# A change to a kernel

A Trainium2 kernel in Tile for eight cores. Each change is traced through the code before it is run; then its result is given, and at the end why.

## The inputs

From the reference program:

~~~python
D_MODEL = 2048
BATCH = 1
SEQ = 256
DEPTH = 1
DN_HEADS = 16
DN_DK = 128
DN_DV = 128
DN_CONV = 4
DN_CHUNK = 64
DN_QK = DN_HEADS * DN_DK
DN_V = DN_HEADS * DN_DV
DA_HEADS = 16
DA_HEAD_DIM = 64
DA_V_DIM = 2 * DA_HEAD_DIM
DA_QK = DA_HEADS * 2 * DA_HEAD_DIM
DA_V = DA_HEADS * DA_V_DIM
Q_BLOCK = 128
D_FF = -(-8 * D_MODEL // (3 * 256)) * 256
DEEPNORM_ALPHA = (2 * DEPTH) ** 0.25
DEEPNORM_BETA = (8 * DEPTH) ** -0.25
LN_EPS = 1e-5
RMS_EPS = 1e-6
IN_SIZES = (DN_QK, DN_QK, DN_V, DN_V, DN_HEADS, DN_HEADS, DA_QK, DA_QK, DA_V, D_MODEL, D_MODEL)
D_IN = sum(IN_SIZES)
kernel_name = 'hybrid_gdn_diffattn_alibi_deepnorm'
_drawn_inputs = setup_float32
def setup_float32(seed: int = 0) -> dict:
    key = jax.random.key(0)
    ks = jax.random.split(key, 16)
    f32 = jnp.float32
    bounds = _partition_bounds()
    def dense(k, shape, fan_in, gain=1.0):
        return jax.random.normal(k, shape, f32) * (gain * fan_in ** -0.5)
    col_scale = np.ones((D_IN,), np.float32)
    col_scale[bounds[2]:bounds[3]] = DEEPNORM_BETA
    col_scale[bounds[8]:bounds[9]] = DEEPNORM_BETA
    x = jax.random.normal(ks[0], (BATCH, SEQ, D_MODEL), f32)
    w_in = dense(ks[1], (DEPTH, D_MODEL, D_IN), D_MODEL) * jnp.asarray(col_scale)
    conv_w = dense(ks[2], (DEPTH, DN_CONV, 2 * DN_QK + DN_V), DN_CONV)
    a_log = jnp.log(jax.random.uniform(ks[3], (DEPTH, DN_HEADS), f32, 1.0, 16.0))
    dt = jnp.exp(jax.random.uniform(ks[4], (DEPTH, DN_HEADS), f32, math.log(1e-3), math.log(1e-1)))
    dt_bias = dt + jnp.log(-jnp.expm1(-dt))
    dn_norm_w = 1.0 + 0.02 * jax.random.normal(ks[5], (DEPTH, DN_DV), f32)
    da_lambda = 0.1 * jax.random.normal(ks[6], (DEPTH, 4, DA_HEAD_DIM), f32)
    da_norm_w = 1.0 + 0.02 * jax.random.normal(ks[7], (DEPTH, DA_V_DIM), f32)
    w_branch_a = dense(ks[8], (DEPTH, DN_V, D_MODEL), DN_V, DEEPNORM_BETA)
    w_branch_b = dense(ks[9], (DEPTH, DA_V, D_MODEL), DA_V, DEEPNORM_BETA)
    w_out = dense(ks[10], (DEPTH, D_MODEL, D_MODEL), D_MODEL, DEEPNORM_BETA)
    ln_g = 1.0 + 0.02 * jax.random.normal(ks[11], (DEPTH, 2, D_MODEL), f32)
    ln_b = 0.02 * jax.random.normal(ks[12], (DEPTH, 2, D_MODEL), f32)
    w_gate = dense(ks[13], (DEPTH, D_MODEL, D_FF), D_MODEL, DEEPNORM_BETA)
    w_up = dense(ks[14], (DEPTH, D_MODEL, D_FF), D_MODEL, DEEPNORM_BETA)
    w_down = dense(ks[15], (DEPTH, D_FF, D_MODEL), D_FF, DEEPNORM_BETA)
    return {'x': x, 'w_in': w_in, 'conv_w': conv_w, 'a_log': a_log, 'dt_bias': dt_bias,
            'dn_norm_w': dn_norm_w, 'da_lambda': da_lambda, 'da_norm_w': da_norm_w,
            'w_branch_a': w_branch_a, 'w_branch_b': w_branch_b, 'w_out': w_out,
            'ln_g': ln_g, 'ln_b': ln_b, 'w_gate': w_gate, 'w_up': w_up, 'w_down': w_down}
def setup_float32(seed=0):
    import zlib
    import numpy as np
    out = dict(_drawn_inputs(seed))
    spreads = {}
    factors = {'a_log': 3.048, 'dn_norm_w': 8.0, 'da_lambda': 3.354, 'da_norm_w': 8.0}
    for name, (base, spread) in spreads.items():
        noise = np.random.default_rng([zlib.crc32(name.encode()), seed]).standard_normal(out[name].shape)
        drawn = base * np.exp(spread * noise) if base else spread * noise
        out[name] = __import__('jax').numpy.asarray(drawn.astype(out[name].dtype))
    for name, factor in factors.items():
        out[name] = (out[name] * factor).astype(out[name].dtype)
    return out
def setup_inputs():
    return {k: jnp.asarray(v).astype(jnp.bfloat16) for k, v in setup_float32(0).items()}
~~~

## The kernel

This version passes the check below. Parts that the changes do not touch are left out, as marked.

~~~python
import ml_dtypes
import numpy as np
import concourse.bass as bass
from concourse import mybir
F32 = mybir.dt.float32
BF = mybir.dt.bfloat16
AF = mybir.ActivationFunctionType
OP = mybir.AluOpType
AX = mybir.AxisListType
ALPHA = 2.0 ** 0.25
RMS_EPS = 1e-6
LN_EPS = 1e-5
SQS = (128 * RMS_EPS * 2.0 ** 13) ** 0.5
SYNC = mybir.DependencyInfo(mybir.DependencyClass.Sync, mybir.DependencyReason.DATA)
ALL = ("core_a", "core_b", "hbm")
DQ, DK, DV, DZ, DB, DA_, AQ, AK, AV, GA, GB = (
    0, 2048, 4096, 6144, 8192, 8208, 8224, 10272, 12320, 14368, 16416)
def input_shard_spec():
    return {
        "a_log": (None, ALL),
        "dt_bias": (None, ALL),
        "w_branch_a": (None, None, ALL),
        "w_branch_b": (None, None, ALL),
        "w_out": (None, None, ALL),
        "w_gate": (None, None, ALL),
        "w_up": (None, None, ALL),
        "w_down": (None, ALL, None),
    }
def _consts():
    i = np.arange(128)
    same = (i[:, None] // 64) == (i[None, :] // 64)
# ... lines 32 to 60 left out
class Plan:
    def __init__(self):
        self.free = {"P": 0.0, "V": 0.0, "S": 0.0, "G": 0.0}
        self.ev, self.chains, self.cur, self.held = {}, [], None, {}
    def add(self, pri, gen, scope=None):
        self.chains.append({"pri": pri, "gen": gen, "t": 0.0, "last": None, "ev": [], "lock": None, "scope": scope})
    def op(self, eng, cost):
        c = self.cur
        if c is None:
            return
        start = max(self.free[eng], c["t"] + (0.2 if c["last"] not in (None, eng) else 0.0))
        self.free[eng] = c["t"] = start + cost
        c["last"] = eng
    def done(self, name, lag=0.0):
        self.ev[name] = (self.cur["t"] if self.cur else 0.0) + lag
    def side(self):
        return _Side(self)
    def release(self, name):
        self.held[name] -= 1
    def ready(self, c):
        if any(e not in self.ev for e in c["ev"]):
            return None
        if c["lock"] and self.held.get(c["lock"][0], 0) >= c["lock"][1]:
            return None
        t = c["t"] + (0.2 if c["last"] not in (None, "P") else 0.0)
        return max([t] + [self.ev[e] for e in c["ev"]])
# ... lines 87 to 127 left out
    def __init__(self, plan):
        self.p = plan
    def __enter__(self):
        self.save = (self.p.cur["t"], self.p.cur["last"])
    def __exit__(self, *a):
        self.p.cur["t"], self.p.cur["last"] = self.save
class Eng:
    def __init__(self, real, key, plan):
        self._a = (real, key, plan)
    def __getattr__(self, name):
        real, key, plan = self._a
# ... lines 139 to 149 left out
                fast = all(x.dtype == BF and x.tensor.name.split("_")[0] not in ("acc", "op", "dn") for x in aps)
# ... lines 151 to 163 left out
def kernel(tc, ins, outs):
    nc = tc.nc
    plan = Plan()
    V, S, G, T = (Eng(e, k, plan) for e, k in ((nc.vector, "V"), (nc.scalar, "S"), (nc.gpsimd, "G"), (nc.tensor, "P")))
# ... lines 168 to 172 left out
    ET = mybir.EngineType
    with tc.sbuf_pool(name="sb", bufs=1) as sb, tc.psum_pool(name="ps", bufs=1) as pp:
        def t_(name, shape, dt=BF, tag=None, bufs=1):
            if tag is None:
                return sb.tile(shape, dt, name=name)
            return sb.tile(shape, dt, name=name, tag=tag, bufs=bufs)
        def d_(name, shape, dt=BF, tag=None, bufs=1):
            if tag is None:
                return dnp.tile(shape, dt, name=name)
            return dnp.tile(shape, dt, name=name, tag=tag, bufs=bufs)
        late = []
        def l_(name, shape, dt=BF, tag=None, bufs=1):
            if tag is None:
                return late[0].tile(shape, dt, name=name)
            return late[0].tile(shape, dt, name=name, tag=tag, bufs=bufs)
        cnt = [0]
        def ps(tag, shape, dt=F32):
            cnt[0] += 1
            return pp.tile(shape, dt, name=f"{tag}_{cnt[0]}", tag=tag, bufs={"acc": 2, "op": 2, "dn": 4}[tag])
# ... lines 192 to 201 left out
        def ld(out, in_, us, name=None, eng=None, gap=0):
            d = (eng or nc.sync).dma_start(out=out, in_=in_)
            if gap and len(loads) >= gap:
                tc.add_manual_dep(d.ins, loads[-gap].ins.name, SYNC, reason="pace weight loads")
            loads.append(d)
            clock[0] += us
            if name:
                plan.ev[name] = clock[0] + 2.1
        cb = t_("cb", list(bfp.shape))
        C = {k: cb[:, o:o + n] for k, (o, n) in off.items()}
        dn_scope = tc.sbuf_pool(name="dnp", bufs=1)
        dnp = dn_scope.__enter__()
        xr = dnp.tile([128, 2, 2048], BF, name="xr", tag="x8", bufs=1)
# ... lines 215 to 225 left out
        def wcol(o):
            return bass.ds(pid * 256 + o, 256)
# ... lines 228 to 238 left out
        wda = t_("wda", [128, 3, 16, 256], tag="W2")
        for i_, nm in enumerate(("aq", "ak", "av")):
            wmid[nm] = wda[:, i_]
        for nm in ("z", "ga", "gb"):
            wmid[nm] = t_("w" + nm, [128, 16, 256])
        for nm, o, q in (("k", DK, 4), ("v", DV, 4), ("aq", AQ, 4), ("ak", AK, 2), ("q", DQ, 4), ("z", DZ, 2), ("av", AV, 2), ("ga", GA, 2), ("gb", GB, 2)):
# ... lines 245 to 250 left out
            if nm == "aq":
                ld(cf[:], cf_d[:, :], 0.6)
                ld(slp[:], sl_d[bass.ds(pid, 1), :].partition_broadcast(128), 0.05, "cf")
                ld(nw[:, 0:1], ins["dn_norm_w"][0, :].unsqueeze(1), 0.05)
                ld(nw[:, 1:2], ins["da_norm_w"][0, :].unsqueeze(1), 0.05)
                ld(lmb[:], ins["da_lambda"][0].rearrange("a d -> d a"), 0.1)
                ld(lnr[0:16, :], ins["ln_g"][0, 0, :].rearrange("(k p) -> k p", p=128), 0.02)
                ld(lnr[16:32, :], ins["ln_b"][0, 0, :].rearrange("(k p) -> k p", p=128), 0.02, "small")
        for nm in ("w_branch_a", "w_branch_b", "w_out"):
            w = wmid[nm] = t_(nm, [128, 16, 256])
# ... lines 261 to 266 left out
        with tc.collective(replica_groups=groups, shared_outs=shared, sems=16) as cc, \
                tc.manual_schedule(engines={ET.PE, ET.DVE, ET.Activation, ET.Pool}):
            sem = iter(cc.sems)
            def gather(name, dst, src, pattern, how="repeat", us=3.4):
                s = next(sem)
                inc = cc.remote_dma_broadcast_einops(dst, src, remote_sem=s, **{how: pattern})
                cc.wait_inc(s, inc, acquire=[dst])
                plan.done(name, us)
            xT = t_("xT", [128, 16, 256])
            xown = t_("xown", [128, 2, 256], F32)
            U = [slice(0, 64), slice(64, 128)]
            ea = t_("ea", [128, 4], F32)
            w4 = d_("w4", [128, 16, 4])
            cw = d_("cw", [128, 6, 4])
            dg_ = d_("dgc", [128, 6, 4, 128])
            sil = d_("sil", [128, 6, 256])
            QKD = d_("QKD", [128, 4, 128])
            hbs = {nm: d_(f"hb{nm}", [128, 2, 260]) for nm in "qkv"}
            for nm in "kvq":
                G.memset(hbs[nm][:, :, 0:4], 0.0)
            G.memset(QKD[:], 0.0)
            S.activation(ea[:, 0:2], ald[:, 0:2], AF.Exp)
            S.activation(ea[:, 2:4], ea[:, 0:2], AF.Softplus)
            def setup():
                for j in range(4):
                    yield f"x{j}"
                    for kk in range(2):
                        p = ps("dn", [128, 2, 2, 128], BF)
                        for a in range(2):
                            k = 4 * j + 2 * kk + a
                            for t in range(2):
                                T.transpose(p[:, a, t, :], xr[:, t, 128 * k:128 * k + 128], C["ident"])
                        k = 4 * j + 2 * kk
                        with plan.side():
                            (V.tensor_copy if kk else S.copy)(xT[:, k:k + 2, :].rearrange("p a (t f) -> p a t f", t=2), p[:])
                            plan.done(f"xT{j}")
                plan.done("xT", 0.7)
            def convw():
                yield ["cw4", "xT0"]
                cwp = ps("dn", [128, 6, 4], BF)
                for s_ in range(3):
                    for h in range(2):
                        T.transpose(cwp[:, 2 * s_ + h, :], cw4[:, s_, 128 * h:128 * h + 128], C["ident"][0:4, 0:4])
                V.tensor_copy(cw[:], cwp[:])
                yield "xT"
                V.tensor_scalar(xown[:], xT[:, bass.ds(pidv * 2, 2), :], ALPHA, None, OP.mult)
                for s_ in (1, 2, 0):
                    for h in range(2):
                        i_ = 2 * s_ + h
                        V.tensor_tensor(dg_[:, i_], C["ident"].unsqueeze(1).to_broadcast([128, 4, 128]), cw[:, i_, :].unsqueeze(2).to_broadcast([128, 4, 128]), OP.mult)
                    plan.done(f"dgc{s_}")
                    if s_ == 1:
                        yield "wba"
                        V.tensor_copy(w4[:, :, 0:2], wba[:, :, bass.ds(pidv * 2, 2)])
                        V.tensor_copy(w4[:, :, 2:4], wba[:, :, bass.ds(pidv * 2 + 16, 2)])
                        plan.done("w4", 0.2)
            def block(nm, p, rows, evs, ts_=slice(0, 256)):
                w = wmid[nm]
                n = 0
                per = len(evs)
                for k0 in range(0, 16, 16 // per):
                    yield evs[k0 * per // 16]
                    for k in range(k0, k0 + 16 // per):
                        for h in range(2):
                            T.matmul(p[:, h, :], w[:, k, 128 * h:128 * h + 128], rows[:, k, ts_], start=(k == 0 and h == 0), stop=(k == 15), skip_group_check=True)
                            n += 1
                            if n % (4 if p.shape[2] == 128 else 2) == 0 and n < 32:
                                yield None
            def conv(s_, nm, pri):
# ... lines 336 to 340 left out
                hb = hbs[nm]
                with plan.side():
                    S.copy(hb[:, 0, 4:260], acc[:, 0, :])
                V.tensor_copy(hb[:, 1, 4:260], acc[:, 1, :])
# ... lines 345 to 348 left out
                cp_ = ps("dn", [128, 2, 256])
# ... lines 350 to 352 left out
                th = d_(f"th{s_}", [128, 2, 256], tag="th", bufs=2)
                S.activation(th[:], cp_[:], AF.Tanh, scale=0.5)
                V.scalar_tensor_tensor(sil[:, 2 * s_:2 * s_ + 2, :], th[:], 1.0, cp_[:], OP.add, OP.mult)
                plan.done("sil" + nm)
            phl = d_("phl", [128, 2, 4])
            nbeta = d_("nbeta", [128, 2, 2], F32)
            Rhl = d_("Rhl", [128, 2, 4, 64])
            Pc = d_("Pc", [128, 2, 4, 2])
            egs = d_("egs", [128, 16], F32)
            DTi = d_("DTi", [128, 4, 64])
            DTs = d_("DTs", [128, 4, 64])
            EGB = d_("EGB", [128, 2, 4, 64])
            def decay():
                yield ["w4", "xT"]
                bap = ps("dn", [128, 2, 4])
                for t in range(2):
                    for k in range(16):
                        T.matmul(bap[:, t, :], xT[:, k, 128 * t:128 * t + 128], w4[:, k, :], start=(k == 0 and t == 0), stop=(k == 15), skip_group_check=True)
                za = d_("za", [128, 2, 2], F32)
                V.tensor_tensor(za[:], bap[:, :, 2:4], ald[:, 2:4].unsqueeze(1).to_broadcast([128, 2, 2]), OP.add)
                sp = d_("sp", [128, 2, 2], F32)
                S.activation(sp[:], za[:], AF.Softplus)
                bt = d_("bt", [128, 2, 2], F32)
                with plan.side():
                    S.activation(bt[:], bap[:, :, 0:2], AF.Tanh, scale=0.5)
                    plan.free["S"] += 1.3
                V.tensor_tensor(sp[:], sp[:], ea[:, 0:2].unsqueeze(1).to_broadcast([128, 2, 2]), OP.mult)
                sp4 = sp[:].rearrange("p t h -> p (t h)")
                V.tensor_copy(phl[:, 0, :], sp4)
                V.tensor_tensor(phl[:, 1, :], sp4, phl[:, 0, :], OP.subtract)
                for i_ in range(2):
                    G.tensor_tensor(Rhl[:, i_], C["tri64"].unsqueeze(1).to_broadcast([128, 4, 64]), phl[:, i_, :].unsqueeze(2).to_broadcast([128, 4, 64]), OP.mult)
                for i_ in range(2):
                    G.tensor_tensor(Pc[:, i_], C["ch"].unsqueeze(1).to_broadcast([128, 4, 2]), phl[:, i_, :].unsqueeze(2).to_broadcast([128, 4, 2]), OP.mult)
                with plan.side():
                    V.tensor_scalar(nbeta[:], bt[:], -0.5, -0.5, OP.mult, OP.add)
                yield None
                dtp = ps("dn", [128, 4, 64])
                for u in range(2):
                    for i_ in range(2):
                        T.matmul(dtp[U[u]], C["sup"][U[u], U[u]], Rhl[U[u], i_], start=i_ == 0, stop=False, skip_group_check=True, tile_position=(64 * u, 64 * u))
                    T.matmul(dtp[U[u]], C["ident"][U[u], U[u]], C["big"][U[u]].unsqueeze(1).to_broadcast([64, 4, 64]), start=False, stop=True, skip_group_check=True, tile_position=(64 * u, 64 * u))
                S.activation(DTi[:], dtp[:], AF.Exp, scale=-1.0)
                G.tensor_tensor(DTs[:], DTi[:], C["id64"].unsqueeze(1).to_broadcast([128, 4, 64]), OP.subtract)
                plan.done("DTs")
                yield None
                gsp = ps("dn", [128, 16])
                for i_ in range(2):
                    T.matmul(gsp[:, 0:4], C["tri"], phl[:, i_, :], start=i_ == 0, stop=i_ == 1, skip_group_check=True)
                    T.matmul(gsp[:, 4:8], C["sup"], phl[:, i_, :], start=False, stop=i_ == 1, skip_group_check=True)
                    T.matmul(gsp[:, 8:16], C["ones"], Pc[:, i_].rearrange("p b c -> p (b c)"), start=False, stop=i_ == 1, skip_group_check=True)
                S.activation(egs[:], gsp[:], AF.Exp, scale=-1.0)
                plan.done("egs")
                yield "silk"
                for u in range(2):
                    gbp = ps("dn", [128, 4, 64])
                    for i_ in range(2):
                        T.matmul(gbp[:], C["ones"][U[u], :], Rhl[U[u], i_], start=i_ == 0, stop=i_ == 1, tile_position=(64 * u, 0))
                    S.activation(EGB[:, u], gbp[:], AF.Exp, scale=-1.0)
                plan.done("EGB")
            def kslice(h, n):
                return sil[:, 2 + h, 64 * n:64 * n + 64]
            def tile8(fn):
                for b in range(4):
                    for u in range(2):
                        fn(b, U[u], u)
            def prod(l_, r_):
                p = ps("dn", [128, 4, 64])
                tile8(lambda b, q, u: T.matmul(p[q, b, :], l_[q, b, :], r_[q, b, :], start=b == 0, stop=True, skip_group_check=True, tile_position=(64 * u, 64 * u)))
                return p
            ks_ = d_("ks_", [128, 3, 4], F32)
            kab = d_("kab", [128, 4], F32)
            hbr = d_("hbr", [128, 4], F32)
            kg = d_("kg", [128, 4, 128])
            kt = d_("kt", [128, 4, 128])
            vt = d_("vt", [128, 4, 128])
            wT = d_("wT", [128, 2, 4, 64])
            xvn = d_("xvn", [128, 4, 128], F32)
            vn = d_("vn", [128, 4, 128])
            bias = d_("bias", [128, 2, 256], F32)
            Sst = [None] + [d_(f"S{n}", [128, 2, 128]) for n in (1, 2, 3)]
            def delta():
                yield ["silk", "DTs"]
                sqk = d_("sqk", [128, 2, 256])
                S.activation(sqk[:], sil[:, 2:4, :], AF.Square)
                yield None
                ksp = ps("dn", [128, 4])
                for t in range(2):
                    for h in range(2):
                        T.matmul(ksp[:, 2 * t + h:2 * t + h + 1], sqk[:, h, 128 * t:128 * t + 128], C["ones"][:, 0:1], start=(t + h == 0), stop=True, skip_group_check=True)
                kkp = ps("dn", [128, 4, 64])
                for t in range(2):
                    for h in range(2):
                        for u in range(2):
                            kk = kslice(h, 2 * t + u)
                            T.matmul(kkp[U[u], 2 * t + h, :], kk, kk, start=(t + h == 0), stop=True, skip_group_check=True, tile_position=(0, 64 * u))
                V.tensor_scalar(ks_[:, 0, :], ksp[:], 4 * RMS_EPS, None, OP.add)
                V.reciprocal(kab[:], ks_[:, 0, :])
                V.tensor_tensor(kab[:], kab[:], nbeta[:].rearrange("p t h -> p (t h)"), OP.mult)
                DTb = d_("DTb", [128, 4, 64])
                V.tensor_tensor(DTb[:], DTs[:], kab[:].unsqueeze(2).to_broadcast([128, 4, 64]), OP.mult)
                NT = d_("NT0", [128, 4, 64], tag="NT", bufs=2)
                V.tensor_tensor(NT[:], kkp[:], DTb[:], OP.mult)
                with plan.side():
                    V.tensor_scalar(hbr[:], kab[:], -0.5, None, OP.mult)
                    G.tensor_tensor(out=ks_[:, 1, :], in0=ks_[:, 0, :], in1=nhalf[:], op=OP.pow)
                    G.tensor_tensor(ks_[:, 2, :], ks_[:, 0, :], ks_[:, 1, :], OP.mult)
                    plan.done("rk")
                yield None
                npp = ps("dn", [128, 4, 64], BF)
                tile8(lambda b, q, u: T.transpose(npp[q, b, :], NT[q, b, :], C["ident"][q, q], tile_position=(64 * u, 64 * u)))
                N = d_("N0", [128, 4, 64], tag="N", bufs=3)
                S.copy(N[:], npp[:])
                XT = d_("XT0", [128, 4, 64], tag="XT", bufs=2)
                with plan.side():
                    V.tensor_tensor(XT[:], NT[:], C["id64"].unsqueeze(1).to_broadcast([128, 4, 64]), OP.add)
                yield None
                for lv in range(1, 7):
# ... lines 471 to 476 left out
                    if lv < 6:
                        N = d_(f"N{lv}", [128, 4, 64], tag="N", bufs=3)
                        with plan.side():
                            S.copy(N[:], n2[:])
                        if lv < 5:
                            NT = d_(f"NT{lv}", [128, 4, 64], tag="NT", bufs=2)
                            V.tensor_copy(NT[:], n2t[:])
                    if lv > 1:
                        XTn = d_(f"XT{lv - 1}", [128, 4, 64], tag="XT", bufs=2)
                        if lv < 6:
                            with plan.side():
                                V.tensor_tensor(XTn[:], xp[:], XT[:], OP.add)
                        else:
                            V.tensor_tensor(XTn[:], xp[:], XT[:], OP.add)
                        XT = XTn
                    yield None
                yield ["kg", "vt"]
                up = ps("dn", [128, 4, 128])
                tile8(lambda b, q, u: T.matmul(up[q, b, :], XT[q, b, :], vt[q, b, :], start=b == 0, stop=True, skip_group_check=True, tile_position=(64 * u, 64 * u)))
                V.tensor_tensor(vn[U[0], 0:2, :], up[U[0], 0:2, :], hbr[U[0], 0:2].unsqueeze(2).to_broadcast([64, 2, 128]), OP.mult)
                for u in (1, 0):
                    wp = ps("dn", [128, 4, 64])
                    for b in range(4):
                        T.matmul(wp[:, b, :], kg[U[u], b, :], XT[U[u], b, :], start=b == 0, stop=True, skip_group_check=True, tile_position=(64 * u, 0))
                    with plan.side():
                        S.copy(wT[:, u], wp[:])
                with plan.side():
                    V.tensor_tensor(xvn[:], up[:], hbr[:].unsqueeze(2).to_broadcast([128, 4, 128]), OP.mult)
                for n in range(4):
                    t, u = n // 2, n % 2
                    q = U[u]
                    if n:
                        yield None
                        wsp = ps("dn", [128, 2, 128])
                        for h in range(2):
                            T.matmul(wsp[q, h, :], wT[:, u, 2 * t + h, :], Sst[n][:, h, :], start=h == 0, stop=True, skip_group_check=True, tile_position=(0, 64 * u))
                        for h in range(2):
                            b = 2 * t + h
                            V.scalar_tensor_tensor(vn[q, b, :], wsp[q, h, :], kab[q, b:b + 1], xvn[q, b, :], OP.mult, OP.add)
                    plan.done(f"vn{n}")
                    if n < 3:
                        yield None
                        sp_ = ps("dn", [128, 2, 128])
                        for h in range(2):
                            T.matmul(sp_[:, h, :], kt[q, 2 * t + h, :], vn[q, 2 * t + h, :], start=h == 0, stop=True, skip_group_check=True, tile_position=(64 * u, 0))
                        if n == 0:
                            S.copy(Sst[1][:], sp_[:])
                        else:
                            for h in range(2):
                                c = 8 + 2 * (2 * t + h) + u
                                V.scalar_tensor_tensor(Sst[n + 1][:, h, :], Sst[n][:, h, :], egs[:, c:c + 1], sp_[:, h, :], OP.mult, OP.add)
                        plan.done(f"S{n + 1}")
            def ktok():
                yield ["silk", "egs"]
                kp = ps("dn", [128, 4, 128], BF)
                for t in range(2):
                    for h in range(2):
                        T.transpose(kp[:, 2 * t + h, :], sil[:, 2 + h, 128 * t:128 * t + 128], C["ident"])
                kps = d_("kps", [128, 4, 128], tag="th", bufs=2)
                S.copy(kps[:], kp[:])
                G.tensor_tensor(kg[:], kps[:], egs[:, 0:4].unsqueeze(2).to_broadcast([128, 4, 128]), OP.mult)
                G.tensor_tensor(kt[:], kps[:], egs[:, 4:8].unsqueeze(2).to_broadcast([128, 4, 128]), OP.mult)
                plan.done("kg")
                yield "cf"
                for h in range(2):
                    G.tensor_scalar(bias[:, h, :], cf[:, 0:256], slp[:, h:h + 1], None, OP.mult)
                plan.done("bias")
            def vtok():
                yield ["silv", "rk"]
                vp = ps("dn", [128, 4, 128], BF)
                for t in range(2):
                    for h in range(2):
                        T.transpose(vp[:, 2 * t + h, :], sil[:, 4 + h, 128 * t:128 * t + 128], C["ident"])
                for b in range(4):
                    S.activation(vt[:, b, :], vp[:, b, :], AF.Copy, scale=ks_[:, 2, b:b + 1])
                plan.done("vt")
            sqq = d_("sqq", [128, 2, 256])
            qd = d_("qd", [128, 2, 256])
            def qside():
                yield ["silq", "EGB"]
                S.activation(sqq[:], sil[:, 0:2, :], AF.Square, scale=SQS)
                qkp = ps("dn", [128, 4, 64])
                for t in range(2):
                    for h in range(2):
                        for u in range(2):
                            n = 2 * t + u
                            T.matmul(qkp[U[u], 2 * t + h, :], kslice(h, n), sil[:, h, 64 * n:64 * n + 64], start=(t + h == 0), stop=True, skip_group_check=True, tile_position=(0, 64 * u))
                for u in range(2):
                    V.tensor_tensor(QKD[U[u], :, U[u]], qkp[U[u]], DTi[U[u]], OP.mult)
                for h in range(2):
                    G.tensor_tensor(qd[:, h, :].rearrange("p (t u c) -> p t u c", t=2, u=2), sil[:, h, :].rearrange("p (t u c) -> p t u c", t=2, u=2), EGB[:].rearrange("p u (t h) c -> p t u h c", h=2)[:, :, :, h, :], OP.mult)
                plan.done("qd")
            aq = d_("aq", [128, 2, 256])
            ak = d_("ak", [128, 2, 256])
            av = d_("av", [128, 2, 256])
            def proj(nm):
                yield [f"w{nm}0", "xT"]
                yield ("acc", 2)
                p = ps("acc", [128, 2, 256])
                if nm == "av":
                    n = 0
                    for j in range(2):
                        yield f"wav{j}"
                        for k in range(8 * j, 8 * j + 8):
                            for t in range(2):
                                T.matmul(p[:, t, :], xT[:, k, 128 * t:128 * t + 128], wmid["av"][:, k, :], start=(k == 0 and t == 0), stop=(k == 15), skip_group_check=True)
                                n += 1
                                if n % 2 == 0 and n < 32:
                                    yield None
                    S.copy(av[:], p[:])
                else:
                    yield from block(nm, p, xT, [f"w{nm}{j}" for j in range(4 if nm == "aq" else 2)])
                    if nm == "aq":
                        S.activation(aq[:], p[:], AF.Copy, scale=0.125)
                    else:
                        V.tensor_copy(ak[:], p[:])
                plan.release("acc")
                plan.done(nm)
# ... lines 595 to 598 left out
            def gate(nm, t):
                yield [f"w{nm}0", "xT"]
                yield ("acc", 2)
                ts_ = slice(128 * t, 128 * t + 128)
                p = ps("acc", [128, 2, 128])
                yield from block(nm, p, xT, [f"w{nm}0", f"w{nm}1"], ts_)
                o = gates[nm]
                if nm == "z":
                    tt = d_(f"tz{t}", [128, 2, 128])
                    S.activation(tt[:], p[:], AF.Tanh, scale=0.5)
                    V.scalar_tensor_tensor(o[:, :, ts_], tt[:], 1.0, p[:], OP.add, OP.mult)
                else:
                    S.activation(o[:, :, ts_], p[:], AF.Tanh, scale=0.5)
                plan.release("acc")
                plan.done(f"{nm}{t}_")
            nwc = d_("nwc", [128, 2], F32)
            nlam = d_("nlam", [128, 1], F32)
            lnc = t_("lnc", [128, 32], F32)
            def small():
                yield ["small", "mainv"]
                V.tensor_scalar(nwc[:, 0:1], nw[:, 0:1], 0.5, None, OP.mult)
                V.tensor_scalar(nwc[:, 1:2], nw[:, 1:2], 0.8, None, OP.mult)
                lpr = d_("lpr", [64, 2], F32)
                lv_ = lmb[:].rearrange("p (a b) -> p a b", b=2)
                V.tensor_tensor(lpr[:], lv_[:, :, 0], lv_[:, :, 1], OP.mult)
                lph = d_("lph", [64, 2, 2])
                V.tensor_copy(lph[:, 0, :], lpr[:])
                V.tensor_tensor(lph[:, 1, :], lpr[:], lph[:, 0, :], OP.subtract)
                lnp = ps("dn", [128, 32], BF)
                T.transpose(lnp[:], lnr[:], C["ident"][0:32, 0:32])
                V.tensor_copy(lnc[:], lnp[:])
                yield None
                lmp = ps("dn", [128, 2])
                T.matmul(lmp[:], C["ones"][0:64, :], lph[:, 0, :], start=True, stop=False)
                T.matmul(lmp[:], C["ones"][0:64, :], lph[:, 1, :], start=False, stop=True)
                lme = d_("lme", [128, 2], F32)
                S.activation(lme[:], lmp[:], AF.Exp)
                V.scalar_tensor_tensor(nlam[:], lme[:, 1:2], -0.2, lme[:, 0:1], OP.add, OP.subtract)
                plan.done("small_")
            def rms(op_, br, t):
                osq = d_(f"osq{br}{t}", [128, 2, 128], tag="osq", bufs=2)
                S.activation(osq[:], op_[:, 0:2, :], AF.Square)
                yield None
                mp = ps("dn", [128, 2])
                for h in range(2):
                    T.matmul(mp[:, h:h + 1], osq[:, h, :], C["onesi"], start=h == 0, stop=br == 1, skip_group_check=True)
                    if br == 0:
                        T.matmul(mp[:, h:h + 1], sqq[:, h, 128 * t:128 * t + 128], C["oneq"], start=False, stop=True, skip_group_check=True)
                rc = d_(f"rc{br}{t}", [128, 2, 2], F32)
                V.tensor_scalar(rc[:, 0, :], mp[:], RMS_EPS if br else 512 * RMS_EPS * RMS_EPS, None, OP.add)
                G.tensor_tensor(out=rc[:, 1, :], in0=rc[:, 0, :], in1=nhalf[:, 0:2], op=OP.pow)
                yield None
                dd = d_(f"rdd{br}{t}", [128, 2, 128], tag="rdd", bufs=2)
                for h in range(2):
                    V.tensor_scalar(dd[:, h, :], C["ident"], rc[:, 1, h:h + 1], None, OP.mult)
                yield None
                rp = ps("dn", [128, 2, 128])
                T.matmul(rp[:], C["ones"], dd[:], start=True, stop=True)
                r = d_(f"orr{br}{t}", [128, 2, 128], F32, tag="orr", bufs=2)
                oo = d_(f"oo{br}{t}", [128, 2, 128])
                if br == 0:
                    V.scalar_tensor_tensor(r[:], zs[:, :, 128 * t:128 * t + 128], nwc[:, 0:1], rp[:], OP.mult, OP.mult)
                else:
                    S.activation(r[:], rp[:], AF.Copy, scale=nwc[:, 1:2])
                V.tensor_tensor(oo[:], op_[:, 0:2, :], r[:], OP.mult)
                plan.release("op")
                gather(f"og{br}{t}", og[br][t][:], oo[:], "R p h f -> S p (R h) f")
            def dn_out(t):
                yield [f"vn{2 * t + 1}", f"S{2 * t + 1}", "qd", f"z{t}_", "small_"]
                yield ("op", 2)
                op_ = ps("op", [128, 2, 128])
                for h in range(2):
                    T.matmul(op_[:, h, :], vn[:, 2 * t + h, :], QKD[:, 2 * t + h, :], start=(h == 0), stop=False, skip_group_check=True)
                    for n in (2 * t, 2 * t + 1):
                        if n == 0:
                            continue
                        o = 64 * (n % 2)
                        T.matmul(op_[:, h, o:o + 64], Sst[n][:, h, :], qd[:, h, 64 * n:64 * n + 64], start=False, stop=True, skip_group_check=True)
                yield from rms(op_, 0, t)
            def diff(t):
                if t == 0:
                    yield ["aq", "ak", "bias", "small_"]
                    x8 = d_("x8", [128, 4096], tag="x8", bufs=1)
                    pos = [0]
                    def x8v(*shape):
                        n = int(np.prod(shape))
                        v = x8[:, pos[0]:pos[0] + n]
                        pos[0] += n
                        return v.rearrange("p (a b c) -> p a b c" if len(shape) == 3 else "p (a b) -> p a b", **dict(zip("abc", shape)))
                    x8t.extend(((x8v(2, 2, 128), x8v(2, 128), x8v(2, 1, 128)), (x8v(2, 2, 256), x8v(2, 256), x8v(2, 2, 128))))
                else:
                    yield "diff0"
                ee, pd, pT = x8t[t]
                W = 128 * (t + 1)
                rs = d_(f"rs{t}", [128, 2, 2], F32)
                nm_ = d_(f"nm{t}", [128, 2, 2], F32)
                for m in range(2):
                    sc = ps("dn", [128, 2, W])
                    for h in range(2):
                        T.matmul(sc[:, h, :], aq[64 * m:64 * m + 64, h, 128 * t:128 * t + 128], ak[64 * m:64 * m + 64, h, 0:W], start=h == 0, stop=True, skip_group_check=True)
                    V.tensor_tensor(sc[:], sc[:], bias[:, :, 256 - W:256], OP.add)
                    V.tensor_reduce(nm_[:, m, :], sc[:], AX.X, OP.max, negate=True)
                    with plan.side():
                        for h in range(2):
                            S.activation(ee[:, m, h, :], sc[:, h, :], AF.Exp, bias=nm_[:, m, h:h + 1], accum_out=rs[:, m, h:h + 1])
                    if m == 0:
                        yield None
                ri = d_(f"ri{t}", [128, 2, 2], F32)
                plan.cur["t"] += 0.7
                yield None
                V.reciprocal(ri[:], rs[:])
                V.tensor_scalar(ri[:, 1, :], ri[:, 1, :], nlam[:], None, OP.mult)
                for h in range(2):
                    V.tensor_scalar(ee[:, 1, h, :], ee[:, 1, h, :], ri[:, 1, h:h + 1], None, OP.mult)
                    V.scalar_tensor_tensor(pd[:, h, :], ee[:, 0, h, :], ri[:, 0, h:h + 1], ee[:, 1, h, :], OP.mult, OP.add)
                if t == 0:
                    plan.done("diff0")
                yield None
                ptp = ps("dn", [128, 2, t + 1, 128], BF)
                for h in range(2):
                    for kt_ in range(t + 1):
                        T.transpose(ptp[:, h, kt_, :], pd[:, h, 128 * kt_:128 * kt_ + 128], C["ident"])
                V.tensor_copy(pT[:], ptp[:])
                yield "av"
                yield ("op", 2)
                op_ = ps("op", [128, 2, 128])
                for h in range(2):
                    for kt_ in range(t + 1):
                        T.matmul(op_[:, h, :], av[:, kt_, 128 * h:128 * h + 128], pT[:, h, kt_, :], start=(h == 0 and kt_ == 0), stop=kt_ == t, skip_group_check=True)
                yield from rms(op_, 1, t)
            x8t = []
            wAB = []
            def load_ab():
                yield "mainq"
                wA = sb.tile([128, 2, 16, 384], BF, name="wA", tag="W1", bufs=1)
# ... lines 734 to 739 left out
                wB = sb.tile([128, 16, 640], BF, name="wB", tag="W2", bufs=1)
# ... lines 741 to 747 left out
            def open_late():
                dn_scope.__exit__(None, None, None)
                scope = tc.sbuf_pool(name="late", bufs=1, reuse_waits="tile")
                late.append(scope.__enter__())
                late.append(scope)
                wd = l_("wd", [128, 6, 2048])
                late.append(wd)
                V.memset(wd[64:128, 5, :], 0.0)
                for t in range(2):
                    hT = l_(f"hT{t}", [128, 6, 128])
                    V.memset(hT[64:128, 5, :], 0.0)
                    hTs.append(hT)
                    xs = l_(f"xs{t}", [128, 16, 32])
                    V.memset(xs[:, :, 16:32], 0.0)
                    xss.append(xs)
                    xns.append(l_(f"xn{t}", [128, 16, 128]))
                plan.ev["late"] = max(plan.free.values())
            def load_wd():
# ... lines 766 to 771 left out
                        ld(wd[0:n, j, o:o + 1024], ins["w_down"][0][128 * j:128 * j + n, o:o + 1024], 0.8, gap=2)
                for d in loads[first:first + 2]:
                    tc.add_manual_dep(d.ins, trig["y0"].ins.name, SYNC, reason="exchange first")
                for j in range(4):
                    ld(lg[32 * j:32 * j + 32, :], ins["ln_g"][0, 1, 512 * j:512 * j + 512].partition_broadcast(32), 0.1, gap=2)
                    ld(lb[32 * j:32 * j + 32, :], ins["ln_b"][0, 1, 512 * j:512 * j + 512].partition_broadcast(32), 0.1, gap=2)
                plan.done("wd", 14.0)
            trig = {}
            hTs, xss, xns = [], [], []
            def merge(t):
                ts_ = slice(128 * t, 128 * t + 128)
                mm = [None, None]
                order = ((1, "w_branch_b", tgb, "gb"), (0, "w_branch_a", tga, "ga"))
                for br, nm, tg, gn in order:
                    yield [f"og{br}{t}", f"{gn}{t}_"]
                    yield ("acc", 2)
                    p = ps("acc", [128, 2, 128])
                    yield from block(nm, p, og[br][t], [f"{nm}0", f"{nm}1"], slice(0, 128))
                    m_ = t_(f"m{br}{t}", [128, 2, 128], F32, tag="mm", bufs=2)
                    V.scalar_tensor_tensor(m_[:], tg[:, :, ts_], 1.0, p[:], OP.add, OP.mult)
                    plan.release("acc")
                    mm[br] = m_
                mb = t_(f"mb{t}", [128, 2, 128], tag="mb", bufs=2)
                V.tensor_tensor(mb[:], mm[0][:], mm[1][:], OP.add)
                gather(f"mg{t}", mg[t][:], mb[:], "R p h f -> S p (R h) f")
                yield f"mg{t}"
                yield ("acc", 2)
                p = ps("acc", [128, 2, 128])
                yield from block("w_out", p, mg[t], ["w_out0", "w_out1"], slice(0, 128))
                yb = t_(f"yb{t}", [128, 2, 128], tag="yb", bufs=2)
                V.scalar_tensor_tensor(yb[:], p[:], 0.5, xown[:, :, ts_], OP.mult, OP.add)
                plan.release("acc")
                s1 = next(sem)
                inc = cc.remote_dma_broadcast_einops(yg[t][:], yb[:], remote_sem=s1, repeat="R p h f -> S p (R h) f")
                plan.done(f"yy{t}", 3.4)
                trig[f"y{t}"] = cc.last_trigger
                plan.done(f"sent_y{t}")
                ysq = t_(f"ysq{t}", [128, 2, 128], tag="ysq", bufs=1)
                S.activation(ysq[:], yb[:], AF.Square)
                yield None
                stp = ps("dn", [128, 2])
                for i_, src in enumerate((yb, ysq)):
                    for c in range(2):
                        T.matmul(stp[:, i_:i_ + 1], src[:, c, :], C["ones"][:, 0:1], start=(i_ == 0 and c == 0), stop=c == 1, skip_group_check=True)
                st = t_(f"st{t}", [128, 2], F32)
                V.tensor_scalar(st[:], stp[:], 1.0 / 2048, None, OP.mult)
# ... lines 818 to 820 left out
            def ln1(t):
# ... lines 822 to 832 left out
                bp = ps("dn", [128, 2, 128])
                T.matmul(bp[:], C["ones"], dd[:], start=True, stop=True)
                bc = l_(f"bc{t}", [128, 2, 128])
                S.copy(bc[:], bp[:])
                xn = xns[t]
                for q in range(4):
# ... lines 839 to 841 left out
                    yv = yg[t][:, qs, :]
                    V.tensor_tensor(yv, yv, bc[:, 0:1, :].to_broadcast([128, 4, 128]), OP.subtract)
                    V.tensor_tensor(yv, yv, bc[:, 1:2, :].to_broadcast([128, 4, 128]), OP.mult)
                    for k in range(4 * q, 4 * q + 4):
                        with plan.side():
                            if k % 4 == 1:
                                V.tensor_scalar(xn[:, k, :], yg[t][:, k, :], lnc[:, k:k + 1], lnc[:, 16 + k:17 + k], OP.mult, OP.add)
                            elif k % 4 == 2:
                                G.tensor_scalar(xn[:, k, :], yg[t][:, k, :], lnc[:, k:k + 1], lnc[:, 16 + k:17 + k], OP.mult, OP.add)
                            else:
                                S.activation(xn[:, k, :], yg[t][:, k, :], AF.Identity, bias=lnc[:, 16 + k:17 + k], scale=lnc[:, k:k + 1])
                    plan.done(f"xn{t}{q}", 0.8)
                plan.cur["t"] += 1.0
                yield None
                V.tensor_scalar(xss[t][:, :, 0:16], xn[:, :, bass.ds(pidv * 16, 16)], ALPHA, None, OP.mult)
            def ffn(t):
# ... lines 858 to 861 left out
                for cp in range(3):
                    tag = ("op", "acc")[cp % 2]
                    yield (tag, 2)
                    p = ps(tag, [128, 2, 2, 128])
                    order = [(ci, i_, k) for ci in range(2) for i_ in range(1 if cp == 2 and ci else 2) for k in range(16)]
                    if cp == 0:
                        order.sort(key=lambda e: e[2])
# ... lines 869 to 882 left out
                    gg = l_(f"fgg{t}{cp}", [128, 2, 128], F32, tag="fgg", bufs=2)
                    S.activation(tt[:], p[:, :, 0, :], AF.Tanh, scale=0.5)
                    V.scalar_tensor_tensor(gg[:], tt[:], 1.0, p[:, :, 0, :], OP.add, OP.mult)
                    if cp < 2:
# ... lines 887 to 894 left out
            def down(t):
# ... lines 896 to 898 left out
                for j in range(4):
                    p = ps("dn", [128, 512])
# ... lines 901 to 904 left out
                    o = 512 * j
                    with plan.side():
                        S.copy(ds_[:, o:o + 256], p[:, 0:256])
                    with plan.side():
                        V.tensor_copy(ds_[:, o + 256:o + 512], p[:, 256:512])
                        if j % 2:
# ... lines 911 to 913 left out
            def final(t):
# ... lines 915 to 918 left out
                for j in range(4):
                    for i_ in range(4):
                        T.matmul(fp_[32 * j:32 * j + 32, 128 * i_:128 * i_ + 128], xs[:, 4 * j + i_, :], C["ident"], start=i_ == 0, stop=False, skip_group_check=True, tile_position=(0, 32 * j))
                for hf in range(2):
                    yield f"dg{t}{hf}"
                    for j in (2 * hf, 2 * hf + 1):
                        T.matmul(fp_[32 * j:32 * j + 32, :], C["sel"], dg[t][:, 512 * j:512 * j + 512], start=False, stop=True, skip_group_check=True, tile_position=(0, 32 * j))
                b6 = l_(f"b6{t}", [128, 6], F32)
                V.bn_stats(b6[:], fp_[:])
# ... lines 928 to 931 left out
                tp = ps("dn", [128, 2])
# ... lines 933 to 942 left out
                V.scalar_tensor_tensor(f1[:], f0[:], ms[:, 3:4], lb[:], OP.mult, OP.add)
                yield None
                for hf in range(2):
                    s1 = next(sem)
                    inc = 0
                    js = slice(2 * hf, 2 * hf + 2)
                    for j in (2 * hf, 2 * hf + 1):
                        inc += cc.remote_dma_broadcast_einops(fg[t][:, j, :], f1[32 * j:32 * j + 16, :], remote_sem=s1, repeat="R t f -> S (R t) f")
                    cc.wait_inc(s1, inc, acquire=[fg[t][:, js, :]])
                    nc.sync.dma_start(out=outs[0][0][128 * t:128 * t + 128, 1024 * hf:1024 * hf + 1024], in_=fg[t][:, js, :].rearrange("p j f -> p (j f)"))
            def start(f, *a):
                def g():
                    yield None
                    yield from f(*a)
                return g()
            for pri, gen, scope in (
                (0, setup(), "dn"), (1, convw(), "dn"), (2, decay(), "dn"), (2, delta(), "dn"),
                (10, start(conv, 1, "k", 1.5), "dn"), (11, start(conv, 2, "v", 4), "dn"), (14, start(conv, 0, "q", 4), "dn"),
                (3, ktok(), "dn"), (3.5, vtok(), "dn"), (4.5, qside(), "dn"), (6, small(), "dn"),
                (12, proj("aq"), "dn"), (13, proj("ak"), "dn"), (16, proj("av"), "dn"), (15, gate("z", 0), "dn"),
                (3, dn_out(0), "dn"), (5, diff(0), "dn"), (6, diff(1), "dn"), (4, dn_out(1), "dn"),
                (17, gate("ga", 0), "late0"), (18, gate("gb", 0), "late0"), (19, gate("z", 1), "dn"),
                (21, gate("ga", 1), "late0"), (20, gate("gb", 1), "late0"),
                (-1, load_ab(), None), (-1, load_wd(), None), (6.5, merge(0), None), (6.6, merge(1), None),
                (2, ln1(0), None), (3, ln1(1), None), (7, ffn(0), None), (9, ffn(1), None), (8, down(0), None), (10, down(1), None),
                (1, final(0), None), (1, final(1), None),
            ):
                plan.add(pri, gen, scope)
            plan.run([("dn", open_late)])
            late[1].__exit__(None, None, None)
~~~

## The check

Each version is built for the chip and then run in the instruction-level simulator with its race detector on. The run must end, and the outputs must be finite and agree with the reference within bounds. A version can fail by a data race, a semaphore race, a deadlock, NaN or inf, wrong values, a read of memory that it has not written, or a refusal by the build. The simulator fills memory that was never written with NaN and refuses most reads of bytes that still belong to an earlier tile. Tile gives a tile its slot at its first write; tiles of one tag take their slots in the order in which the code first writes them, while other ready work may be reordered; a deadlock over slots is found when the kernel is built.

## Change 1, to the kernel above

~~~diff
--- before.py
+++ after.py
@@ -287,6 +287,11 @@
             G.memset(QKD[:], 0.0)
             S.activation(ea[:, 0:2], ald[:, 0:2], AF.Exp)
             S.activation(ea[:, 2:4], ea[:, 0:2], AF.Softplus)
+            warm = d_("warm", [128, 512])
+            V.memset(warm[:], 0.0)
+            wps_ = ps("dn", [128, 512])
+            for _ in range(7):
+                T.matmul(wps_[:], warm[:, 0:128], warm[:], start=True, stop=True)
             def setup():
                 for j in range(4):
                     yield f"x{j}"
@@ -403,12 +408,14 @@
                     T.matmul(gsp[:, 8:16], C["ones"], Pc[:, i_].rearrange("p b c -> p (b c)"), start=False, stop=i_ == 1, skip_group_check=True)
                 S.activation(egs[:], gsp[:], AF.Exp, scale=-1.0)
                 plan.done("egs")
-                yield "silk"
+            def decayq():
+                yield ["silq", "egs"]
+                gbp = [ps("dn", [128, 4, 64]) for u in range(2)]
                 for u in range(2):
-                    gbp = ps("dn", [128, 4, 64])
                     for i_ in range(2):
-                        T.matmul(gbp[:], C["ones"][U[u], :], Rhl[U[u], i_], start=i_ == 0, stop=i_ == 1, tile_position=(64 * u, 0))
-                    S.activation(EGB[:, u], gbp[:], AF.Exp, scale=-1.0)
+                        T.matmul(gbp[u][:], C["ones"][U[u], :], Rhl[U[u], i_], start=i_ == 0, stop=i_ == 1, tile_position=(64 * u, 0))
+                for u in range(2):
+                    S.activation(EGB[:, u], gbp[u][:], AF.Exp, scale=-1.0)
                 plan.done("EGB")
             def kslice(h, n):
                 return sil[:, 2 + h, 64 * n:64 * n + 64]
@@ -493,13 +500,16 @@
                 yield ["kg", "vt"]
                 up = ps("dn", [128, 4, 128])
                 tile8(lambda b, q, u: T.matmul(up[q, b, :], XT[q, b, :], vt[q, b, :], start=b == 0, stop=True, skip_group_check=True, tile_position=(64 * u, 64 * u)))
-                V.tensor_tensor(vn[U[0], 0:2, :], up[U[0], 0:2, :], hbr[U[0], 0:2].unsqueeze(2).to_broadcast([64, 2, 128]), OP.mult)
+                wps = []
                 for u in (1, 0):
                     wp = ps("dn", [128, 4, 64])
                     for b in range(4):
                         T.matmul(wp[:, b, :], kg[U[u], b, :], XT[U[u], b, :], start=b == 0, stop=True, skip_group_check=True, tile_position=(64 * u, 0))
+                    wps.append((u, wp))
+                for u, wp in wps:
                     with plan.side():
                         S.copy(wT[:, u], wp[:])
+                V.tensor_tensor(vn[U[0], 0:2, :], up[U[0], 0:2, :], hbr[U[0], 0:2].unsqueeze(2).to_broadcast([64, 2, 128]), OP.mult)
                 with plan.side():
                     V.tensor_tensor(xvn[:], up[:], hbr[:].unsqueeze(2).to_broadcast([128, 4, 128]), OP.mult)
                 for n in range(4):
@@ -554,7 +564,8 @@
             qd = d_("qd", [128, 2, 256])
             def qside():
                 yield ["silq", "EGB"]
-                S.activation(sqq[:], sil[:, 0:2, :], AF.Square, scale=SQS)
+                with plan.side():
+                    S.activation(sqq[:], sil[:, 0:2, :], AF.Square, scale=SQS)
                 qkp = ps("dn", [128, 4, 64])
                 for t in range(2):
                     for h in range(2):
@@ -624,6 +635,7 @@
                 lph = d_("lph", [64, 2, 2])
                 V.tensor_copy(lph[:, 0, :], lpr[:])
                 V.tensor_tensor(lph[:, 1, :], lpr[:], lph[:, 0, :], OP.subtract)
+                yield None
                 lnp = ps("dn", [128, 32], BF)
                 T.transpose(lnp[:], lnr[:], C["ident"][0:32, 0:32])
                 V.tensor_copy(lnc[:], lnp[:])
@@ -787,7 +799,7 @@
                     yield ("acc", 2)
                     p = ps("acc", [128, 2, 128])
                     yield from block(nm, p, og[br][t], [f"{nm}0", f"{nm}1"], slice(0, 128))
-                    m_ = t_(f"m{br}{t}", [128, 2, 128], F32, tag="mm", bufs=2)
+                    m_ = t_(f"m{br}{t}", [128, 2, 128], F32, tag="mm", bufs=4)
                     V.scalar_tensor_tensor(m_[:], tg[:, :, ts_], 1.0, p[:], OP.add, OP.mult)
                     plan.release("acc")
                     mm[br] = m_
@@ -958,7 +970,7 @@
             for pri, gen, scope in (
                 (0, setup(), "dn"), (1, convw(), "dn"), (2, decay(), "dn"), (2, delta(), "dn"),
                 (10, start(conv, 1, "k", 1.5), "dn"), (11, start(conv, 2, "v", 4), "dn"), (14, start(conv, 0, "q", 4), "dn"),
-                (3, ktok(), "dn"), (3.5, vtok(), "dn"), (4.5, qside(), "dn"), (6, small(), "dn"),
+                (4.4, decayq(), "dn"), (3, ktok(), "dn"), (3.5, vtok(), "dn"), (4.5, qside(), "dn"), (6, small(), "dn"),
                 (12, proj("aq"), "dn"), (13, proj("ak"), "dn"), (16, proj("av"), "dn"), (15, gate("z", 0), "dn"),
                 (3, dn_out(0), "dn"), (5, diff(0), "dn"), (6, diff(1), "dn"), (4, dn_out(1), "dn"),
                 (17, gate("ga", 0), "late0"), (18, gate("gb", 0), "late0"), (19, gate("z", 1), "dn"),
~~~

### Trace

1. The diff, hunk by hunk.
- Warm-up: new SBUF tile `warm` [128,512] BF in `dnp`, memset on V; new PSUM tile `wps_` with tag "dn" (4 bufs), seven matmuls, no reader.
- `decay` ends at `plan.done("egs")`; a new generator `decayq` takes the EGB part, waits for "silq" and "egs", and holds two "dn" tiles at once.
- `delta`: both `wp` tiles are allocated before either copy; the `vn` write moves after the wT copies.
- `qside`: the `sqq` activation goes inside `plan.side()`.
- `small`: one more `yield None` before `lnp`.
- `merge`: tag "mm" goes from 2 to 4 bufs.
- Chain list: `decayq()` at priority 4.4, scope "dn".

2. Warm-up operands. `V.memset(warm[:], 0.0)` writes all 512 columns before `warm[:, 0:128]` (stationary, 128x128) and `warm[:]` (moving, 128x512) are read. The output is [128,512] F32, which is 2048 bytes, one bank. The Trainium skill's PSUM page limits a matmul output to one bank of 512 fp32, so the shape fits exactly. Inputs are finite zeros.

3. Does `wps_`, which nobody reads, hold its "dn" slot for ever? Tile's release depends on all accessors of the tile; here those are the seven matmuls, each `start=True, stop=True`. The slot frees after the last of them. The next user of that slot is the fifth "dn" tile, first written by PE or by a waiter on PE, so the cycle does not arise. Seven writes to one bank all come from TensorE, and the PSUM page says MATMULs start and complete in program order, so the bank is not contested.

4. Do stale bits in that bank harm a later tile? Each `start=True` clears the bank's bits over four quadrants, then sets 512 columns. Later "dn" tiles begin each quadrant with a start: for example `kkp` uses `start=(t + h == 0)` for u=0 and u=1, which gives a clear in both partition halves. `gsp[:, 0:4]` starts at i_=0 and clears the bank, so `gsp[:, 4:8]` with start=False overwrites. No change there.

5. Name collision: the warm tile is `wps_`, and `delta` introduces a local list `wps`. Is either name a closure variable used elsewhere? `ps` is the allocator and is not rebound; `wps` is local to the generator `delta`. Neither shadows anything printed.

6. Is the code before `plan.run` traced with `cur` None? `Plan.op` returns when `c is None`, as for the existing `G.memset(QKD[:], 0.0)`. The wrapped `T.matmul` outside a chain depends on lines of `__getattr__` and `call` that are left out; it is the only PE op at top level. For V, S and G the same path already runs with `cur` None (`S.activation(ea...)`, `G.memset`). A PE branch that touched `cur` cannot be ruled out from print, yet `op` guards it explicitly.

7. `decayq`, first wait: "silq" is set by `conv(0, "q")` through `plan.done("sil" + nm)`, and "egs" by `decay`. Does either depend on EGB? `conv` q prints no wait on it in its visible lines, and `decay` no longer waits for "silk". `qside` waits on ["silq","EGB"], and EGB is now set by `decayq`. The chain is silq, egs → EGB → qd; no circle. Rhl is written by G in `decay` before `dtp`, and "egs" comes after that, so its bytes have a writer in trace order.

8. `decayq` slots: `gbp = [ps(...) for u in range(2)]` makes two tiles, with first writes at the u=0 and u=1 matmuls in that order. Two of four slots are held until their activations. There is no `yield` between the first write and the read, so no other chain's tile enters in between. Even if all four slots were held, the earlier holders have their readers already traced, except tiles held over a yield.

9. Which "dn" tiles stay unread over a yield? In `diff`, `sc` is consumed before `yield None`; `rms` reads `mp` and `rp` at once; `conv` holds `cp_` up to the Tanh and `V.scalar_tensor_tensor`, whose yields lie in lines left out. In `delta`'s level loop, `n2`, `n2t` and `xp` are made in lines left out but are read before the `yield None`.

10. `delta` peak: `up`, `wp`(1), `wp`(0) are three live "dn" tiles out of four. Previously `up` and one or two. First-write order is up, wp u=1, wp u=0, and each needs a slot whose earlier reader is already traced. No fourth allocation occurs before the copies: `wsp` or `sp_` comes after `yield None`, by which time the copies and the reads of `up` by vn and xvn are traced. Deadlock closes there: PE waits only for earlier instructions of other engines.

11. Does moving the `vn` write lose its ordering? It is traced before the n loop: n=0, u=0, b=0,1 reads `vn[q, 2*t+h, :]` in `kt` matmuls. The tile hook sees the write before those reads. For n=1, q=U[1], `vn[64:128, 0:2]` is written from wsp and `xvn`, and xvn is written before. For n=3 vn[64:128, 2:4] likewise. `hbr` was written in the first part of `delta`. V reads `up` with one PSUM input, allowed by the PSUM page's limit of one tensor from PSUM; `hbr` broadcast lies in SBUF.

12. wT: `for u, wp in wps` visits (1, wp1) then (0, wp0), so `wT[:, 1]` and `wT[:, 0]` each receive their own tile. n=1 uses u=1, n=2 uses u=0: both filled. Could the `for b` loop from `tile8` leak a wrong b? Later `b = 2*t+h` is set before use. Correct.

13. `qside`: `plan.side()` saves and restores only `t` and `last`, which is planner state. `sqq` is still written in trace order before `rms(op_, 0, t)`, whose chain waits "qd".

14. `small`: the added yield may let others interleave; `lph` and `lnr` are in single-buffered tiles of their own, and `lnp` is now made after the yield and read at once.

15. `decay` finishing sooner: `ktok` waits "silk" itself, so `kslice` reads have their writer. `EGB` has no reader but `qside`.

16. Space: `warm` adds 1024 bytes per partition in `dnp`; "mm" adds two slots of 2*128*4 = 1024 bytes, 2048 in all, in `sb`. Total growth is about 3 KiB; the whole sum cannot be formed, as many tiles are in lines left out. `late` follows `dnp`, with `reuse_waits="tile"`, so `warm`'s bytes pass to late tiles only after its accessors.

17. "mm" at 4 bufs: m10, m00, m11, m01 get four slots; fewer waits than before.

18. Weighing: no circle, no unwritten operand and no unordered access is met. The remaining risks are the unprinted space margin and the planner's PE path with `cur` None. The riskiest new access is the pair of `gbp` tiles held with others in tag "dn", closed by the two `S.activation(EGB[:, u], gbp[u][:], ...)` lines that follow without a yield. The forecast is a pass.

Verdict before the run: it passes the check (chance of passing: 84 in 100).

### Result

The version passed the check.

## Why change 1 passed

A near version deadlocked:

~~~text
concourse.bass_interp.DeadlockException: Deadlock detected!
Tile m00_1406 (needed by I-1407, InstTensorScalarPtr from kernel.py::141) is waiting for a slot of tag 'mm' of pool 'sb' (bufs=2); all of that tag's slots are held by m10_1291, m11_1371.
If the tiles on a line above must be live at the same time, raise bufs= for their tag or give some of them another tag.
Core 0, ins I-1409, InstTensorTensor from kernel.py::141 deadlocked waiting for instruction I-1407, InstTensorScalarPtr from kernel.py::141 to complete in instruction I-1409
[cut]
~~~

From that version to this one:

~~~diff
--- before.py
+++ after.py
@@ -800,5 +800,5 @@
                     p = ps("acc", [128, 2, 128])
                     yield from block(nm, p, og[br][t], [f"{nm}0", f"{nm}1"], slice(0, 128))
-                    m_ = t_(f"m{br}{t}", [128, 2, 128], F32, tag="mm", bufs=2)
+                    m_ = t_(f"m{br}{t}", [128, 2, 128], F32, tag="mm", bufs=4)
                     V.scalar_tensor_tensor(m_[:], tg[:, :, ts_], 1.0, p[:], OP.add, OP.mult)
                     plan.release("acc")
~~~

The place most easily broken is tag "mm" in `merge`. Each `merge(t)` makes two tiles, `m1{t}` then `m0{t}`, and both must live until `V.tensor_tensor(mb[:], mm[0][:], mm[1][:], OP.add)`. Between them stand yields (`yield [f"og{br}{t}", f"{gn}{t}_"]`, `yield ("acc", 2)` and those in `block`), so the plan may run `merge(1)` in the gap.

With two slots, the near version wrote m10, then m11, and then needed a slot for m00. The message says so: `m00_1406` waits for tag 'mm' (bufs=2), "all of that tag's slots are held by m10_1291, m11_1371". I-1409, an InstTensorTensor and likely the add for `mb0`, waits for I-1407, which writes m00. m10 is freed only after that add, and m11 only after the add for `mb1`, which also needs m01, a later tile of the same tag; so the wait is a circle.

`bufs=4` in `t_(f"m{br}{t}", [128, 2, 128], F32, tag="mm", bufs=4)` closes it: the two merges make four tiles in all, so every one has its own slot under any interleaving. That tiles of a tag share `bufs` slots is what the message shows; that a slot returns only after all accessors of its tile is Tile's release rule, which step 3 of the trace uses.

The kernel before the change also had `bufs=2` and passed; probably its plan finished one merge's pair before the other's first tile, since with two slots a first tile of each merge already leaves none for the third. The changed chains shift the plan; that order is not printed.

On a chip. No chip run of this version is shown, and a pass in the simulator leaves that open.

The trace in hindsight. The outcome was right, but the real risk was barely touched. Step 17 counts the four "mm" tiles rightly and concludes "fewer waits than before"; it never asks whether two slots would have closed a circle across the yields. Step 18 names the `gbp` pair as riskiest, while the near version's failure was in "mm".

Step 2 calls the output [128,512] F32 and 2048 bytes, which is right. Step 16's 1024 + 2048 bytes is right: about 3 KiB.

Step 8's "no other chain's tile enters in between" holds in the printed lines.

The pass settles the open doubts on space and on the top-level `T.matmul`. Steps 6, 7 and 9 rested partly on left-out lines. Step 15 is false in its reason: `ktok` does not call `kslice`; `delta` and `qside` do. `qside` waits only for "silq" and "EGB", and with `yield "silk"` gone from the EGB part, no printed wait of `qside` or `decayq` names "silk" any more. That the k part of `sil` is written before `qkp` reads it now rests on the order in which the plan runs the convolutions (k at priority 10, q at 14), and the pass shows only that this order held. Step 12 also ascribes the `for b` loop to `tile8`, while it is `delta`'s own; its conclusion stands.

To carry over. When chains that yield between first writes share a tag and a change alters their priorities or yields, count the tiles that can be live at once over all interleavings and compare with `bufs`; here two merges with two tiles each can need three at once, because the add follows a merge's second tile without a yield, so two slots are too few and four are enough.
